# A change to a kernel

A Trainium2 kernel in raw Bass. Each change is traced through the code before it is run; then its result is given, and at the end why.

## The inputs

From the reference program:

~~~python
D_MODEL = 1024
BATCH = 1
SEQ = 512
DEPTH = 1
GRID_W = 64
CTX_LEN = 256
N_MIXERS = 4
EPS = 1e-6
N_MOD = 6
FNET_GROUPS = 4
FNET_GROUP_DIM = D_MODEL // FNET_GROUPS
NA_HEADS = 16
NA_HEAD_DIM = D_MODEL // NA_HEADS
NA_WIN_ROWS = 8
NA_WIN_COLS = 16
SG_CHUNK = 128
SG_GROUPS = 4
SG_DIM = D_MODEL
SG_GROUP_DIM = SG_DIM // SG_GROUPS
ATT_HEADS = 16
ATT_KV_HEADS = 4
ATT_GROUP = ATT_HEADS // ATT_KV_HEADS
ATT_HEAD_DIM = D_MODEL // ATT_HEADS
ATT_Q_BLOCK = 128
ROPE_THETA = 10000.0
FFN_DIM = 2816
FFN_CONV = 3
MIX_WIDTH = D_MODEL
RWKV_WIDTH = MIX_WIDTH // 2
POOL_WIDTH = MIX_WIDTH - RWKV_WIDTH
HEAD_SIZE = 64
N_HEADS = RWKV_WIDTH // HEAD_SIZE
D_DECAY_LORA = max(32, int(round(1.8 * RWKV_WIDTH ** 0.5 / 32)) * 32)
D_AAA_LORA = max(32, int(round(1.8 * RWKV_WIDTH ** 0.5 / 32)) * 32)
D_GATE_LORA = max(32, int(round(0.6 * RWKV_WIDTH ** 0.8 / 32)) * 32)
POOL_WINDOWS = (2, 4, 8, 16)
N_POOL_GROUPS = len(POOL_WINDOWS)
RWKV_COLS = sum(SPLIT_SIZES[:6])
def setup_inputs(seed=0):
    out = dict(first_inputs(seed))
    for name, value in second_inputs(seed + 1).items():
        if name != "x":
            out[name + "_2"] = value
    return out
def setup_inputs(seed=0):
    import zlib
    import numpy as np
    out = dict(_drawn_inputs(seed))
    spreads = {}
    factors = {'b_mod': 4.217,
     'g_norm_mix': 8.0,
     'g_norm_ffn': 7.515,
     'b_ffn_conv': 38.191,
     'w_lora_up_2': 7.835,
     'a0_2': 4.908,
     'ln_b_2': 8.0,
     'k_k_2': 3.08}
    for name, (base, spread) in spreads.items():
        noise = np.random.default_rng([zlib.crc32(name.encode()), seed]).standard_normal(out[name].shape)
        drawn = base * np.exp(spread * noise) if base else spread * noise
        out[name] = jnp.asarray(drawn.astype(out[name].dtype))
    for name, factor in factors.items():
        out[name] = (out[name] * factor).astype(out[name].dtype)
    return out
~~~

## The kernel

This version passes the check below. Parts that the changes do not touch are left out, as marked.

~~~python
from contextlib import ExitStack
import numpy as np
import concourse.bass as bass
from concourse import mybir
P = 128
T = 512
D = 1024
KT = D // P
F = 2816
FT = F // P
TT_ = T // P
FG = 256
NCOS = T // 2 + 2
NSIN = T // 2
NF = NCOS + NSIN
RW = 512
HS = 64
PAIRS = RW // P
CH = 64
NCH = T // CH
NCP = NCH // 2
EPS = 1e-6
GN_EPS = 64e-5
L2_EPS = 1e-12
KAPPA = float(np.exp(-0.5))
WINDOWS = (2, 4, 8, 16)
PADW = 16
LEVELS = (1, 2, 4, 8, 16, 32)
IN_STARTS_RW = [1536, 1600] + [s + P * p for p in range(PAIRS) for s in (512, 0, 1024)]
IN_STARTS = IN_STARTS_RW + [1696 + P * g for g in range(len(WINDOWS))]
U_DFT = 0
U_FNET = 1
U_UP0 = U_FNET + KT
# ... lines 34 to 36 left out
U_IN = U_DN1 + FT
U_OUT = U_IN + len(IN_STARTS)
U_UP2 = U_OUT + KT
U_DN2 = U_UP2 + 2 * FT
NU = U_DN2 + FT
RING = 4
AHEAD = 3
VEC = {}
NVEC = 0
# ... lines 46 to 51 left out
NCONST = 3 * P + len(WINDOWS) * PADW
NMASK = 4 * P + len(LEVELS) * P + P
INVERT = range(2, len(LEVELS) + 1)
LAST = len(LEVELS)
def fnet_bank(m):
    return 6 if m == 0 else (m - 1) % 4
class Buffers:
    def __init__(self, bank, MB, MK, TT, T, U, X, AA, BT, KT, VT, MT, GH, S, RP, y, ysq, OV, sd):
        self.bank, self.MB, self.MK, self.TT, self.T = bank, MB, MK, TT, T
        self.U, self.X, self.AA, self.BT, self.KT, self.VT = U, X, AA, BT, KT, VT
        self.MT, self.GH, self.S, self.RP, self.y, self.ysq, self.OV, self.sd = MT, GH, S, RP, y, ysq, OV, sd
def _per_level(inner, outer):
    return [x.format(n=n) for n in INVERT for x in inner + (outer if n < LAST else [])]
PE_STEPS = (["tA", "tB", "tK", "tV"] + [f"L{i}" for i in range(NCP)] + [f"K{i}" for i in range(NCP)] + ["t1a", "t1b"]
# ... lines 66 to 68 left out
VE_STEPS = (["tB"] + [f"L{i}" for i in range(NCP)] + [f"K{i}" for i in range(NCP)] + ["D1a", "D1b", "t1b"]
# ... lines 70 to 72 left out
AC_STEPS = (["tA", "tK", "tV", "t1a"] + _per_level(["U{n}a", "U{n}b"], ["t{n}a"])
            + ["AV", "GHa", "OV", "sq", "sd", "affine"])
PO_STEPS = [f"X{n}" for n in INVERT]
def at(steps, pair, name):
    return pair // 2 * len(steps) + steps.index(name) + 1
LAG = 14
def in_turns(pair_program, closing):
    def lane(q):
        for p in range(q, PAIRS, 2):
            yield from pair_program(p)
    even, odd, after_even = lane(0), lane(1), closing()
    for _ in range(LAG):
        next(even)
    for _ in even:
        next(odd)
    for _ in odd:
        next(after_even, None)
    for _ in after_even:
        pass
def build(nc, a_vec, a_const, a_mask, a_x, a_xt, a_cs, a_wmod, a_w, a_lora, a_pool, out):
    f32, f32r = mybir.dt.float32, mybir.dt.float32r
    ACT = mybir.ActivationFunctionType
    ALU = mybir.AluOpType
    MUL, ADD, SUB, MAX = ALU.mult, ALU.add, ALU.subtract, ALU.max
    with ExitStack() as ctx:
        lo_edge = (nc.sbuf_base + 63) // 64 * 64
        place = [lo_edge]
        def reserve(n_floats):
            o = place[0]
            place[0] += (4 * n_floats + 31) // 32 * 32
            return o
        def view(name, shape, offset, dt=f32):
            return nc.alloc_sbuf_tensor_at(name, shape, dt, offset=offset)
        def fresh(name, shape, dt=f32):
            return view(name, shape, reserve(int(np.prod(shape[1:]))), dt)
        raw = fresh("raw", [P, RING, D])
        o_whi, o_wlo = reserve(RING * D), reserve(RING * D)
        w_hi = view("w_hi", [P, RING, D], o_whi, f32r)
        w_lo = view("w_lo", [P, RING, D], o_wlo, f32r)
        xT = fresh("xT", [P, KT, T])
        o_act = reserve(2 * KT * T)
        act_hi = view("act_hi", [P, KT, T], o_act, f32r)
        act_lo = view("act_lo", [P, KT, T], o_act + 4 * KT * T, f32r)
        o_hid = reserve(2 * FT * T)
        hid_hi = view("hid_hi", [P, FT * T], o_hid, f32r)
        hid_lo = view("hid_lo", [P, FT * T], o_hid + 4 * FT * T, f32r)
        o_misc = reserve(3 * D)
        o_acc = reserve(D)
        sumsq = fresh("sumsq", [P, T])
        o_rstd = reserve(T)
        rstd = view("rstd", [P, T], o_rstd)
        vec = fresh("vec", [P, NVEC])
        const = fresh("const", [P, NCONST])
# ... lines 126 to 128 left out
        ident, ones, bones = const[:, 0:P], const[:, P:2 * P], const[:, 2 * P:3 * P]
        inv_count = const[:, 3 * P:]
        c_silu, gain, sh_dc = small[:, 0:8], small[:, 8:16], small[:, 16:24]
        x_ss, gain2, one_minus_ka, g_both = small[:, 24:28], small[:, 28:36], small[:, 36:40], small[:, 40:48]
        y_dc = small[:, 48:56]
        def v(name, i=0, n=1):
            return vec[:, VEC[name] + i:VEC[name] + i + n]
        def mod(which, m):
            return mods[:, which * KT + m:which * KT + m + 1]
        SH1, SC1, GT1, SH2, SC2, GT2 = range(6)
# ... lines 139 to 146 left out
        sq_buf = view("sq_buf", [P, KT, T], o_hid)
        sq_mid = view("sq_mid", [P, KT, T], o_hid + 4 * KT * T)
        wm_ring = view("wm_ring", [P, 3, D], o_misc)
        mod_acc = view("mod_acc", [P, D], o_acc)
        junk = view("junk", [P, D], o_hid + 4 * FT * T + 4 * TT_ * (D + NF))
        g_buf = view("g_buf", [P, 2, T], o_misc)
        u_buf = view("u_buf", [P, 2, T], o_misc + 4 * 2 * T)
        t_buf = view("t_buf", [P, 2, T], o_hid + 4 * 8 * T)
        a_buf = view("a_buf", [P, 2, T], o_hid + 4 * 10 * T)
        o_tb = o_misc + 4 * 4 * T
        def tiles(name, first, n=1):
            return view(name, [P, n, T], o_hid + 4 * T * first)
        rAR = view("rAR", [P, 2, PAIRS, T], o_hid)
# ... lines 160 to 175 left out
        def half_set(n, **places):
            def w(name, shape):
                return view(f"{name}{n}", shape, places[name])
            return Buffers(
                MB=w("MB", [P, NCP, 4, P]), MK=w("MK", [P, NCP, 4, P]), TT=w("TT", [P, NCP, 2, P]),
                T=w("T", [P, NCP, 2, P]), U=w("U", [P, NCP, 2, P]), X=w("X", [P, NCP, 2, P]), AA=w("AA", [P, NCP, 2, P]),
                BT=w("BT", [P, T]), KT=w("KT", [P, T]), VT=w("VT", [P, T]),
                MT=w("MT", [P, NCH, P]), GH=w("GH", [P, 2, 2 * NCP, HS]),
                S=view(f"S{n}", [P, NCH, P], places["U"]), RP=view(f"RP{n}", [P, T], places["X"]),
                y=view(f"y{n}", [P, T], places["BT"]), ysq=view(f"ysq{n}", [P, T], places["VT"]),
                OV=view(f"OV{n}", [P, T], places["AA"]), sd=view(f"sd{n}", [P, T], places["AA"] + 4 * T), bank=4 * n)
        t4 = 4 * T
        sets = [half_set(0, MB=o_act, MK=o_act + 4 * t4, MT=o_act + 8 * t4, GH=o_act + 10 * t4, TT=o_hid + 32 * t4, T=o_hid + 34 * t4, U=o_hid + 36 * t4,
                         X=o_hid + 38 * t4, AA=o_hid + 40 * t4, BT=o_act + 12 * t4, KT=o_act + 13 * t4, VT=o_act + 14 * t4),
                half_set(1, MB=o_whi, MK=o_whi + 4 * t4, MT=o_wlo + 2 * t4, GH=o_wlo, TT=o_wlo + 6 * t4, T=o_wlo + 4 * t4, U=o_hid + 42 * t4,
                         X=o_misc, AA=o_misc + 2 * t4, BT=o_misc + 4 * t4, KT=o_act + 15 * t4, VT=o_rstd)]
# ... lines 192 to 195 left out
        ps = ctx.enter_context(nc.psum_tensor("ps", [P, 8, T], f32))
        sems = {}
        def sem(name):
            if name not in sems:
                sems[name] = ctx.enter_context(nc.semaphore(name))
            return sems[name]
        raw_full = [sem(f"raw_full{i}") for i in range(RING)]
        wm_full = [sem(f"wm_full{i}") for i in range(3)]
        hi_done, lo_done = sem("hi_done"), sem("lo_done")
        unit_used = sem("unit_used")
        for n in ("loaded_vec", "loaded_const", "loaded_cs", "loaded_xt", "loaded_lora", "loaded_masks"):
# ... lines 207 to 210 left out
        def step_waits(eng, p):
            def on(sems_, steps):
                return lambda name: eng.wait_ge(sems_[p % 2], at(steps, p, name))
            return on(tensor_step, PE_STEPS), on(vector_step, VE_STEPS), on(scalar_step, AC_STEPS), on(pool_step, PO_STEPS)
        def ffn_sems(s):
            return {n: sem(f"f{s}_{n}") for n in ("gate_read", "act_in", "silu", "val_read", "hid", "hid_hi", "hid_lo", "c1", "c2",
                                                  "down_tile", "x_new", "nx_hi", "nx_sq", "nx_lo", "nx_sum", "stat", "sd", "rstd")}
        @block.sync
        def _(sp):
            sp.dma_start(vec[:, :], a_vec).then_inc(sem("loaded_vec"), 16)
            for t in range(TT_):
                sp.dma_start(x_tok[:, t, :], a_x[t * P:(t + 1) * P, :]).then_inc(sem(f"loaded_x{t}"), 16)
            sp.dma_start(cs_raw[:, :, :], a_cs).then_inc(sem("loaded_cs"), 16)
            sp.dma_start(const[:, :], a_const).then_inc(sem("loaded_const"), 16)
            def load_unit(u, slot, turn):
                sp.dma_start(raw[:, slot, :], a_w[u]).then_inc(raw_full[slot], 16)
            def load_wm(i):
                if i >= 3:
                    sp.wait_ge(sem("wm_used"), i - 2)
                sp.dma_start(wm_ring[:, i % 3, :], a_wmod[i]).then_inc(wm_full[i % 3], 16)
            u = 0
            for i in range(6 * KT):
                load_wm(i)
                if i == 3:
                    sp.dma_start(xT[:, :, :], a_xt).then_inc(sem("loaded_xt"), 16)
                if i in (10, 16, 17, 18) or (i > 19 and i % 3 == 0):
                    if u >= RING:
                        sp.wait_ge(lo_done, u - RING + 1)
                    load_unit(u, u % RING, 0)
                    u += 1
            def load_through(first, last):
                n = first
                while n % RING and n < last:
                    sp.wait_ge(lo_done, n - RING + 1)
                    load_unit(n, n % RING, 0)
                    n += 1
                turns = (last - n) // RING
                if turns > 1:
                    with sp.Fori(0, turns) as i:
                        for j in range(RING):
                            sp.wait_ge(lo_done, i * RING + (n + j - RING + 1))
                            sp.dma_start(raw[:, j, :], a_w[bass.ds(i * RING + (n + j), 1)].rearrange("a p n -> p (a n)")).then_inc(raw_full[j], 16)
                    n += turns * RING
                while n < last:
                    sp.wait_ge(lo_done, n - RING + 1)
                    load_unit(n, n % RING, 0)
                    n += 1
            load_through(u, U_UP0 + 8)
            sp.wait_ge(sem("mod_mm"), 6)
            sp.dma_start(lora[:, :, :], a_lora[:, 0:2, :]).then_inc(sem("loaded_lora"), 16)
            sp.dma_start(g_lora[:, :], a_lora[:, 2, :]).then_inc(sem("loaded_lora"), 16)
            sp.dma_start(w_pool[:, :, :], a_pool).then_inc(sem("loaded_lora"), 16)
            load_through(U_UP0 + 8, U_OUT + 2)
            sp.wait_ge(sem("za_read"), PAIRS)
            sp.wait_ge(ffn_sems(1)["stat"], 1)
            sp.dma_start(mask4[:, :], a_mask[:, 0:4 * P]).then_inc(sem("loaded_masks"), 16)
            sp.dma_start(mask_lv[:, :, :], a_mask[:, 4 * P:].rearrange("p (l t) -> p l t", t=P)).then_inc(sem("loaded_masks"), 16)
            load_through(U_OUT + 2, NU)
            for m in range(KT):
                sp.wait_ge(sem("y_out"), m + 1)
                sp.dma_start(out[m * P:(m + 1) * P, :], act_out[:, m, :]).then_inc(sem("stored"), 16)
            sp.wait_ge(sem("stored"), 16 * KT)
        @block.gpsimd
        def _(pool):
            def low(u, slot):
                pool.wait_ge(hi_done, u + 1)
                nc.gpsimd.tensor_tensor(w_lo[:, slot, :], raw[:, slot, :], w_hi[:, slot, :].bitcast(f32), SUB).then_inc(lo_done, 1)
            def low_through(first, last):
                assert first % RING == 0
                with pool.Fori(0, (last - first) // RING) as i:
                    for j in range(RING):
                        low(i * RING + (first + j), j)
                for u in range(first + (last - first) // RING * RING, last):
                    low(u, u % RING)
# ... lines 285 to 287 left out
                def step(ins):
                    n_chain[0] += 1
                    ins.then_inc(sem("pool_chain"), 1)
                    pool.wait_ge(sem("pool_chain"), n_chain[0])
# ... lines 292 to 317 left out
                def did(name, ins):
                    n_step[p % 2] += 1
                    assert at(PO_STEPS, p, name) == n_step[p % 2]
                    ins.then_inc(pool_step[p % 2], 1)
                yield
                yield
                def joining(n):
                    if n == 2:
                        ve_did(f"L{NCP - 1}")
                    else:
                        pe_did(f"U{n - 1}b")
                    for c in range(NCP):
                        ins = nc.gpsimd.tensor_tensor(b.X[:, c, :, :], b.MB[:, c, 0:2, :], mask_lv[:, n - 1:n, :].to_broadcast([P, 2, P]), MUL)
                        if c < NCP - 1:
                            n_chain[0] += 1
                            ins.then_inc(sem("pool_chain"), 1)
                    did(f"X{n}", ins)
# ... lines 335 to 346 left out
            def closing():
                nonlocal u_next
                for name in ("GHb", "Nb", f"S{NCH - 2}", f"S{NCH - 2}"):
                    yield
                    pool.wait_ge(tensor_step[1], at(PE_STEPS, PAIRS - 1, name))
                    low(u_next, u_next % RING)
                    u_next += 1
# ... lines 354 to 360 left out
        def _(act):
            def after(s, n):
                act.wait_ge(s, n)
            def high(u, slot, turn, first=False):
                act.wait_ge(raw_full[slot], 16 * (turn + 1))
                if not first:
                    act.wait_ge(unit_used, u - RING + 1)
                nc.scalar.activation(w_hi[:, slot, :], raw[:, slot, :], ACT.Copy).then_inc(hi_done, 1)
            def high_n(u):
                if u < NU:
                    high(u, u % RING, u // RING, u < RING)
            n_chain = [0]
            def chain(ins):
                n_chain[0] += 1
                ins.then_inc(a_chain, 1)
                act.wait_ge(a_chain, n_chain[0])
# ... lines 377 to 390 left out
                after(sem("seq_mm"), m + 1)
# ... lines 392 to 401 left out
                after(sem("chan_mm"), t + 1)
# ... lines 403 to 405 left out
            def squares(s_new, s_sq, m, dst, ready=None):
                after(s_new, m + 1)
                if ready is not None:
                    after(*ready)
                nc.scalar.activation(dst, xT[:, m, :], ACT.Square).then_inc(s_sq, 1)
            for m in range(KT):
                high_n(U_FNET + m + AHEAD)
                squares(sem("x0_new"), sem("x0_sq"), m, sumsq[:, :] if m == 0 else sq_buf[:, m, :])
            def root(s_stat, s_sd):
                after(s_stat, 1)
                nc.scalar.activation(rstd[:, :], ps[:, 6, :], ACT.Sqrt, bias=v("eps"), scale=1.0 / D).then_inc(s_sd, 1)
            root(sem("x0_stat"), sem("x0_sd"))
            for m in range(KT):
# ... lines 419 to 423 left out
                nc.scalar.activation(act_hi[:, m, :], a_buf[:, m % 2, :], ACT.Copy).then_inc(sem("a_hi"), 1)
            def ffn(stage, u_up, u_dn):
                s = ffn_sems(stage)
                def up_pair(i, first):
                    for q in range(2):
                        j = 2 * i + q
                        for h in range(2):
                            off = u_up + 2 * q + h + AHEAD
                            high(4 * i + off, off % RING, i + off // RING)
                        if stage == 0:
                            act.wait_ge(unit_used, u_up + 2 * j + 1)
                            if not first:
                                act.wait_ge(s["hid_lo"], j - 1)
                            nc.scalar.activation(g_buf[:, q, :], ps[:, 2 * q, :], ACT.Identity, bias=b_conv(j), scale=tap(1, j)).then_inc(s["c1"], 1)
                        act.wait_ge(s["act_in"], j + 1)
                        nc.scalar.activation(g_buf[:, q, :], g_buf[:, q, :], ACT.Silu).then_inc(s["silu"], 1)
                        act.wait_ge(s["hid"], j + 1)
                        nc.scalar.activation(hid_hi[:, bass.ds(j * T, T)], g_buf[:, q, :], ACT.Copy).then_inc(s["hid_hi"], 1)
                up_pair(0, True)
                with act.Fori(1, FT // 2) as i:
                    up_pair(i, False)
                for kt in range(FT):
                    high_n(u_dn + kt + AHEAD)
            def b_conv(j):
                return vec[:, bass.ds(VEC["b_conv"] + j, 1)]
            def tap(k, j):
                return vec[:, bass.ds(VEC["conv"] + k * FT + j, 1)]
            def next_input(s, m, g):
                after(s["x_new"], m + 1)
                nc.scalar.activation(act_hi[:, m, :], xT[:, m, :], ACT.Copy, scale=v(g, m)).then_inc(s["nx_hi"], 1)
                nc.scalar.activation(sumsq[:, :] if m == 0 else sq_buf[:, m, :], xT[:, m, :], ACT.Square).then_inc(s["nx_sq"], 1)
            after(sem("wm_used"), 6 * KT)
            ffn(0, U_UP0, U_DN0)
            s0 = ffn_sems(0)
            after(sem("g_both"), 1)
            for m in range(KT):
                after(s0["x_new"], m + 1)
                nc.scalar.activation(act_hi[:, m, :], xT[:, m, :], ACT.Copy, scale=g_both[:, m:m + 1]).then_inc(s0["nx_hi"], 1)
                nc.scalar.activation(sumsq[:, :] if m == 0 else sq_buf[:, m, :], xT[:, m, :], ACT.Square).then_inc(s0["nx_sq"], 1)
                nc.scalar.activation(sq_mid[:, m, :], xT[:, m, :], ACT.Square, scale=v("g_mid", m)).then_inc(s0["nx_sq"], 1)
            after(s0["stat"], 1)
            nc.scalar.activation(sumsq[:, :], ps[:, 6, :], ACT.Sqrt, bias=v("eps"), scale=1.0 / D).then_inc(s0["sd"], 1)
            after(sem("mid_ms"), 1)
            nc.scalar.activation(rstd[:, :], rstd[:, :], ACT.Sqrt).then_inc(sem("mid_sd"), 1)
            ffn(1, U_UP1, U_DN1)
            s1 = ffn_sems(1)
# ... lines 470 to 502 left out
                def did(name, ins):
                    n_step[p % 2] += 1
                    assert at(AC_STEPS, p, name) == n_step[p % 2], name
                    ins.then_inc(scalar_step[p % 2], 1)
                def copy(name, dst, bank, *pattern, **sizes):
                    pe_did(name)
                    src = ps[:, b.bank + bank, :]
                    did(name, nc.scalar.activation(dst, src.rearrange(*pattern, **sizes) if pattern else src, ACT.Copy))
                def squares_out(name, dst, half, bank):
                    copy(name, dst[:, slice(0, 2) if half == "a" else slice(2, 4), :, :], bank, "q (c h t) -> q c h t", c=2, h=2)
# ... lines 513 to 546 left out
            def mix_hi(p):
                nc.scalar.activation(act_hi[:, p, :], rG[:, p, :], ACT.Copy).then_inc(sem("mix_hi"), 1)
            def pool_hi(g):
                after(sem("pool_mm"), g + 1)
                nc.scalar.activation(act_hi[:, PAIRS + g, :], ps[:, g, :], ACT.Copy, scale=v("pool_scale", g)).then_inc(sem("pool_hi"), 1)
# ... lines 552 to 586 left out
        def _(ve):
            after = ve.wait_ge
            count = {}
            def chain(ins, name=None):
                s = v_chain if name is None else sem(name)
                count[name] = count.get(name, 0) + 1
                ins.then_inc(s, 1)
                ve.wait_ge(s, count[name])
            def tt(o, a, b, op, name=None):
                chain(nc.vector.tensor_tensor(o, a, b, op), name)
            def stt(o, a, s, b, op0, op1, name=None):
                chain(nc.vector.scalar_tensor_tensor(o, a, s, b, op0, op1), name)
            def tsc(o, a, s1, s2, op0, op1, name=None):
                chain(nc.vector.tensor_scalar(o, a, s1, s2, op0, op1), name)
            after(sem("x_sd"), 1)
# ... lines 602 to 607 left out
            after(sem("c_silu"), 1)
            def wm(i):
                vv, k = divmod(i, KT)
                after(wm_full[i % 3], 16 * (i // 3 + 1))
                if k == 0:
                    if vv:
                        after(sem("mod_mm"), vv)
                    tsc(mod_acc[:, :], wm_ring[:, i % 3, :], c_silu[:, 0:1], None, MUL, ALU.bypass, "wm_used")
                else:
                    stt(mod_acc[:, :], wm_ring[:, i % 3, :], c_silu[:, k:k + 1], mod_acc[:, :], MUL, ADD, "wm_used")
            def mod_out(vv):
                after(sem("mod_mm"), vv + 1)
                tt(mods[:, vv * KT:(vv + 1) * KT], ps[:, 7, vv * KT:(vv + 1) * KT], v("b_mod", vv * KT, KT), ADD, "mod_read")
            for vv in (SH1, SC1):
                for k in range(KT):
                    wm(vv * KT + k)
                mod_out(vv)
            stt(gain, mods[:, SC1 * KT:(SC1 + 1) * KT], 1.0, v("g_mix", 0, KT), ADD, MUL)
            tsc(sh_dc, mods[:, SH1 * KT:(SH1 + 1) * KT], float(T), None, MUL, ALU.bypass)
            after(sem("y_raw"), 2 * KT)
# ... lines 628 to 634 left out
            def f_low(t):
                after(sem("f_hi"), t + 1)
                tt(act_lo[:, t, :], f_buf[:, t % 2, :], act_hi[:, t, :].bitcast(f32), SUB, "f_lo")
# ... lines 638 to 664 left out
            def inverse(s_sd, name):
                after(s_sd, 1)
                ve.wait_ge(s_sd, 1)
                chain(nc.vector.reciprocal(rstd[:, :], rstd[:, :]), name)
            inverse(sem("x0_sd"), "x0_rstd")
            def a_low(m):
                after(sem("a_hi"), m + 1)
                tt(act_lo[:, m, :], a_buf[:, m % 2, :], act_hi[:, m, :].bitcast(f32), SUB, "a_lo")
# ... lines 673 to 676 left out
                if m:
                    a_low(m - 1)
            a_low(KT - 1)
            for k in range(KT):
                wm(GT2 * KT + k)
            def ffn(stage, u_up):
                s = ffn_sems(stage)
                def tap(k, j):
                    return vec[:, bass.ds(VEC["conv"] + k * FT + j, 1)]
                def up_pair(i, first):
                    for q in range(2):
                        j = 2 * i + q
                        gate, val, g, u_ = ps[:, 2 * q, :], ps[:, 2 * q + 1, :], g_buf[:, q, :], u_buf[:, q, :]
                        if stage == 0:
                            ve.wait_ge(s["c1"], j + 1)
                            nc.vector.scalar_tensor_tensor(g[:, 1:T], gate[:, 0:T - 1], tap(0, j), g[:, 1:T], MUL, ADD).then_inc(s["c2"], 1)
                            ve.wait_ge(s["c2"], j + 1)
                            nc.vector.scalar_tensor_tensor(g[:, 0:T - 1], gate[:, 1:T], tap(2, j), g[:, 0:T - 1], MUL, ADD).then_inc(s["act_in"], 1)
                            ve.wait_ge(s["silu"], j + 1)
                            ve.wait_ge(unit_used, u_up + 2 * j + 2)
                            nc.vector.tensor_tensor(g, val, g, MUL).then_inc(s["hid"], 1)
                        else:
                            ve.wait_ge(unit_used, u_up + 2 * j + 1)
                            if not first:
                                ve.wait_ge(s["hid_lo"], j - 1)
                            nc.vector.tensor_tensor(g, gate, rstd[:, :], MUL).then_inc(s["act_in"], 1)
                            ve.wait_ge(unit_used, u_up + 2 * j + 2)
                            nc.vector.tensor_tensor(u_, val, rstd[:, :], MUL).then_inc(s["val_read"], 1)
                            ve.wait_ge(s["silu"], j + 1)
                            ve.wait_ge(s["val_read"], j + 1)
                            nc.vector.tensor_tensor(g, g, u_, MUL).then_inc(s["hid"], 1)
                        ve.wait_ge(s["hid_hi"], j + 1)
                        nc.vector.tensor_tensor(hid_lo[:, bass.ds(j * T, T)], g, hid_hi[:, bass.ds(j * T, T)].bitcast(f32), SUB).then_inc(s["hid_lo"], 1)
                up_pair(0, True)
                if stage == 0:
                    mod_out(GT2)
                if stage == 1:
                    ve.wait_ge(ffn_sems(0)["sd"], 1)
                    chain(nc.vector.reciprocal(sumsq[:, :], sumsq[:, :]))
                    for m in range(KT):
                        stt(xT[:, m, :], xT[:, m, :], v("g_mid", m), sumsq[:, :], MUL, MUL)
                with ve.Fori(1, FT // 2) as i:
                    up_pair(i, False)
                ve.wait_ge(s["hid_lo"], FT)
            def next_x(stage, scale, g):
                s, f = ffn_sems(stage), f"f{stage}_"
                gains = g_both if stage == 0 else None if g is None else v(g, 0, KT)
                def low(m):
                    after(s["nx_hi"], m + 1)
                    stt(act_lo[:, m, :], xT[:, m, :], gains[:, m:m + 1], act_hi[:, m, :].bitcast(f32), MUL, SUB, f + "nx_lo")
                for m in range(KT):
                    after(s["down_tile"], m + 1)
                    stt(xT[:, m, :], ps[:, m, :], mod(GT2, m) if scale is None else scale, xT[:, m, :], MUL, ADD, f + "x_new")
                    if gains is not None and m:
                        low(m - 1)
                if gains is not None:
                    low(KT - 1)
                if stage == 0:
                    for m in range(1, KT):
                        after(s["nx_sq"], 2 * m + 1)
                        tt(sumsq[:, :], sumsq[:, :], sq_buf[:, m, :], ADD, f + "nx_sum")
                    for m in range(1, KT):
                        after(s["nx_sq"], 2 * m + 2)
                        tt(sq_mid[:, 0, :], sq_mid[:, 0, :], sq_mid[:, m, :], ADD, "mid_sum")
                    after(s["sd"], 1)
                    tsc(rstd[:, :], ps[:, 6, :], EPS / D, EPS * EPS, MUL, ADD)
                    after(sem("mid_stat"), 1)
                    stt(rstd[:, :], ps[:, 7, :], 1.0 / D, rstd[:, :], MUL, ADD, "mid_ms")
                    after(sem("mid_sd"), 1)
                    chain(nc.vector.reciprocal(rstd[:, :], rstd[:, :]), f + "rstd")
                    return
                for m in range(1, KT):
                    after(s["nx_sq"], m + 1)
                    tt(sumsq[:, :], sumsq[:, :], sq_buf[:, m, :], ADD, f + "nx_sum")
                inverse(s["sd"], f + "rstd")
# ... lines 752 to 760 left out
            def shifted(i, dst):
                after(unit_used, U_IN + i + 1)
                pad = pads[:, i % 2, :]
                tt(pad[:, 1:T + 1], ps[:, i % 4, :], rstd[:, :], MUL)
                tt(diff[:, :], pad[:, 0:T], pad[:, 1:T + 1], SUB)
                stt(dst, diff[:, :], v("mu", i), pad[:, 1:T + 1], MUL, ADD, "in_read")
# ... lines 767 to 803 left out
                def did(name, ins):
                    n_step[p % 2] += 1
                    assert at(VE_STEPS, p, name) == n_step[p % 2], name
                    ins.then_inc(vector_step[p % 2], 1)
                def bank(k, n=1):
                    return ps[:, b.bank + k, :]
                def bank4(k):
                    return bank(k).rearrange("q (c h t) -> q c h t", c=2, h=2)
# ... lines 812 to 883 left out
            def mix_lo(p):
                after(sem("mix_hi"), p + 1)
                tt(act_lo[:, p, :], rG[:, p, :], act_hi[:, p, :].bitcast(f32), SUB, "mix_lo")
            def pool_lo(g):
                after(sem("pool_hi"), g + 1)
                stt(act_lo[:, PAIRS + g, :], ps[:, g, :], v("pool_scale", g), act_hi[:, PAIRS + g, :].bitcast(f32), MUL, SUB, "pool_lo")
            def closing():
# ... lines 891 to 899 left out
                yield
                ve.wait_ge(tensor_step[1], at(PE_STEPS, PAIRS - 1, "Nb"))
                pool_lo(3)
            in_turns(pair, closing)
# ... lines 904 to 919 left out
        def _(pe):
            after = pe.wait_ge
            def three(o, wh, wl, xh, xl, start, stop):
                nc.tensor.matmul(o, wh, xh, start=start, stop=False)
                nc.tensor.matmul(o, wh, xl, start=False, stop=False)
                return nc.tensor.matmul(o, wl, xh, start=False, stop=stop)
            def blk(slot, b):
                return w_hi[:, slot, b * P:(b + 1) * P], w_lo[:, slot, b * P:(b + 1) * P]
            def mod_columns(vv):
                after(sem("wm_used"), KT * (vv + 1))
                for m in range(KT):
                    last = nc.tensor.matmul(ps[:, 7, vv * KT + m:vv * KT + m + 1], mod_acc[:, m * P:(m + 1) * P], ones[:, 0:1], start=True, stop=True)
                last.then_inc(sem("mod_mm"), 1)
            after(sem("cs_lo"), 1)
            for m in range(KT):
# ... lines 935 to 937 left out
                for bank, c0, n in ((b, 0, NCOS), (b + 1, NCOS, NSIN)):
                    for k in range(TT_):
                        after(sem("xn_lo"), k + 1)
                        w = slice(k * D + m * P, k * D + (m + 1) * P)
                        x = slice(k * NF + c0, k * NF + c0 + n)
                        last = three(ps[:, bank, 0:n], xn_hi[:, w], xn_lo[:, w], cs_hi[:, x], cs_lo[:, x], k == 0, k == TT_ - 1)
                last.then_inc(sem("seq_mm"), 1)
            after(sem("loaded_const"), 16)
            mod_columns(SH1)
            mod_columns(SC1)
            after(lo_done, U_DFT + 1)
            for t in range(KT):
# ... lines 950 to 954 left out
                for f, c0, n in ((0, 0, NCOS), (1, NCOS, NSIN)):
                    for kk in range(2):
                        x = slice((2 * g + kk) * NF + c0, (2 * g + kk) * NF + c0 + n)
                        last = three(ps[:, b + f, 0:n], *blk(0, 4 * f + 2 * kk + mm), y_hi[:, x], y_lo[:, x], kk == 0, kk == 1)
                last.then_inc(sem("chan_mm"), 1)
            after(sem("chan_mm"), KT)
            pe.sem_inc(unit_used, 1)
            def unit_by_output(u, slot, bank, ready=None):
                after(lo_done, u + 1)
                for k in range(KT):
                    if ready is not None:
                        after(ready, k + 1)
                    last = three(ps[:, bank, :], *blk(slot, k), act_hi[:, k, :], act_lo[:, k, :], k == 0, k == KT - 1)
                last.then_inc(unit_used, 1)
            for m in range(KT):
                if m >= 4:
                    after(sem("x0_new"), m - 3)
                unit_by_output(U_FNET + m, (U_FNET + m) % RING, fnet_bank(m), sem("f_lo") if m == 0 else None)
                if m == 2:
                    mod_columns(GT1)
                if m == 5:
                    mod_columns(SH2)
            mod_columns(SC2)
            def stat(s_sum, n, s_stat, bank=6, sums=sumsq[:, :]):
                after(s_sum, n)
                nc.tensor.matmul(ps[:, bank, :], ones, sums, start=True, stop=True).then_inc(s_stat, 1)
            stat(sem("x0_sum"), KT - 1, sem("x0_stat"))
            def ffn(stage, u_up, u_dn, ready, mid):
                s = ffn_sems(stage)
                def up_pair(i, first):
                    for q in range(2):
                        j = 2 * i + q
                        for h in range(2):
                            off = u_up + 2 * q + h
                            if not first:
                                if stage == 0:
                                    pe.wait_ge(s["act_in"] if h == 0 else s["hid"], j - 1)
                                else:
                                    pe.wait_ge(s["act_in"] if h == 0 else s["val_read"], j - 1)
                            unit_by_output(4 * i + off, off % RING, 2 * q + h, ready if first and q == 0 and h == 0 else None)
                        if first and q == 0:
                            mid()
                up_pair(0, True)
                with pe.Fori(1, FT // 2) as i:
                    up_pair(i, False)
                def down(kt, u, slot, x, start, stop, signal=True):
                    after(lo_done, u + 1)
                    after(s["hid_lo"], kt + 1)
                    for m in range(KT):
                        last = three(ps[:, m, :], *blk(slot, m), hid_hi[:, x], hid_lo[:, x], start, stop)
                    last.then_inc(unit_used, 1)
                after(lo_done, u_dn + 1)
                for m in (4, 5, 6, 7, 0, 1, 2, 3):
                    if m == 0:
                        after(s["hid"], FT)
                    last = three(ps[:, m, :], *blk(u_dn % RING, m), hid_hi[:, 0:T], hid_lo[:, 0:T], True, False)
                last.then_inc(unit_used, 1)
                for kt in range(1, 4):
                    down(kt, u_dn + kt, (u_dn + kt) % RING, slice(kt * T, (kt + 1) * T), False, False)
                with pe.Fori(1, (FT - 2) // 4) as i:
                    for j in range(4):
                        down(4 * i + j, 4 * i + (u_dn + j), (u_dn + j) % RING, bass.ds((4 * i + j) * T, T), False, False)
                after(lo_done, u_dn + FT)
                after(s["hid_lo"], FT)
                for m in range(KT):
                    for kt in (FT - 2, FT - 1):
                        x = slice(kt * T, (kt + 1) * T)
                        last = three(ps[:, m, :], *blk((u_dn + kt) % RING, m), hid_hi[:, x], hid_lo[:, x], False, kt == FT - 1)
                    last.then_inc(s["down_tile"], 1)
                after(s["down_tile"], KT)
                pe.sem_inc(unit_used, 2)
            ffn(0, U_UP0, U_DN0, sem("a_lo"), lambda: mod_columns(GT2))
            s0, s1, s2 = (ffn_sems(i) for i in range(3))
            def mid_stats():
                after(s0["x_new"], KT)
                stat(s0["nx_sum"], KT - 1, s0["stat"])
                stat(sem("mid_sum"), KT - 1, sem("mid_stat"), 7, sq_mid[:, 0, :])
# ... lines 1032 to 1070 left out
                def did(name, ins):
                    n_step[p % 2] += 1
                    assert at(PE_STEPS, p, name) == n_step[p % 2], name
                    ins.then_inc(tensor_step[p % 2], 1)
                def bank(k):
                    return ps[:, b.bank + k, :]
# ... lines 1077 to 1100 left out
                def systems(half):
                    c0 = 0 if half == "a" else 2
                    return [(c, h, slice(((c - c0) * 2 + h) * P, ((c - c0) * 2 + h + 1) * P)) for c in (c0, c0 + 1) for h in range(2)]
                def flip(n, k0):
                    for k, half in enumerate("ab"):
                        ve_did(f"D{n}{half}")
                        for c, h, o in systems(half):
                            last = nc.tensor.transpose(bank(k0 + k)[:, o], b.TT[:, c, h, :], ident)
                        did(f"t{n}{half}", last)
# ... lines 1110 to 1227 left out
def _columns(a):
    return np.asarray(a).reshape(-1, P).T
def _by_output(w):
    return w.reshape(KT, P, -1, P).transpose(2, 1, 0, 3).reshape(-1, P, D)
# ... lines 1232 to 1250 left out
def kernel(**inputs):
# ... lines 1252 to 1265 left out
    def gated(a, b):
        return np.stack([_by_output(a), _by_output(b)], 1).reshape(-1, P, D)
# ... lines 1268 to 1286 left out
    args = [nc.dram_tensor(k, a.shape, mybir.dt.from_np(a.dtype), kind="ExternalInput").ap() for k, a in arrays.items()]
    result = nc.dram_tensor("result", (D, T), mybir.dt.float32, kind="ExternalOutput").ap()
# ... lines 1289 to 1292 left out
~~~

## The check

Each version is built for the chip and then run in the instruction-level simulator with its race detector on. The run must end, and the outputs must be finite and agree with the reference within bounds. A version can fail by a data race, a semaphore race, a deadlock, NaN or inf, wrong values, a read of memory that it has not written, or a refusal by the build. The simulator fills memory that was never written with NaN and refuses most reads of bytes that still belong to an earlier tile.

## Change 1, to the kernel above

~~~diff
--- before.py
+++ after.py
@@ -54,7 +54,17 @@
 INVERT = range(2, len(LEVELS) + 1)
 LAST = len(LEVELS)
 def fnet_bank(m):
-    return 6 if m == 0 else (m - 1) % 4
+    return (m + 6) % 7
+def wm_places():
+    last, turns, res = {}, {}, []
+    for i in range(6 * KT):
+        n = i % 7 if i < 2 * KT else (i - 2 * KT) % 7 if i < 5 * KT else 11 + i % 4
+        if n > 2 and 2 * KT <= i < 5 * KT:
+            n += 4
+        turns[n] = turns.get(n, 0) + 1
+        res.append((n, turns[n], last.get(n)))
+        last[n] = i
+    return res
 class Buffers:
     def __init__(self, bank, MB, MK, TT, T, U, X, AA, BT, KT, VT, MT, GH, S, RP, y, ysq, OV, sd):
         self.bank, self.MB, self.MK, self.TT, self.T = bank, MB, MK, TT, T
@@ -109,7 +119,8 @@
         o_whi, o_wlo = reserve(RING * D), reserve(RING * D)
         w_hi = view("w_hi", [P, RING, D], o_whi, f32r)
         w_lo = view("w_lo", [P, RING, D], o_wlo, f32r)
-        xT = fresh("xT", [P, KT, T])
+        o_x = reserve(KT * T)
+        xT = view("xT", [P, KT, T], o_x)
         o_act = reserve(2 * KT * T)
         act_hi = view("act_hi", [P, KT, T], o_act, f32r)
         act_lo = view("act_lo", [P, KT, T], o_act + 4 * KT * T, f32r)
@@ -118,8 +129,9 @@
         hid_lo = view("hid_lo", [P, FT * T], o_hid + 4 * FT * T, f32r)
         o_misc = reserve(3 * D)
         o_acc = reserve(D)
-        sumsq = fresh("sumsq", [P, T])
-        o_rstd = reserve(T)
+        o_sums = reserve(2 * T)
+        sumsq = view("sumsq", [P, T], o_sums)
+        o_rstd = o_sums + 4 * T
         rstd = view("rstd", [P, T], o_rstd)
         vec = fresh("vec", [P, NVEC])
         const = fresh("const", [P, NCONST])
@@ -147,7 +159,11 @@
         sq_buf = view("sq_buf", [P, KT, T], o_hid)
         sq_mid = view("sq_mid", [P, KT, T], o_hid + 4 * KT * T)
         wm_ring = view("wm_ring", [P, 3, D], o_misc)
+        wm_early = view("wm_early", [P, 4, D], o_x)
+        wm_mid = view("wm_mid", [P, 4, D], o_hid + 4 * FT * T)
+        wm_late = view("wm_late", [P, 4, D], o_hid + 4 * (FT * T - 4 * D))
         mod_acc = view("mod_acc", [P, D], o_acc)
+        mod_acc2 = view("mod_acc2", [P, D], o_sums)
         junk = view("junk", [P, D], o_hid + 4 * FT * T + 4 * TT_ * (D + NF))
         g_buf = view("g_buf", [P, 2, T], o_misc)
         u_buf = view("u_buf", [P, 2, T], o_misc + 4 * 2 * T)
@@ -200,7 +216,13 @@
                 sems[name] = ctx.enter_context(nc.semaphore(name))
             return sems[name]
         raw_full = [sem(f"raw_full{i}") for i in range(RING)]
-        wm_full = [sem(f"wm_full{i}") for i in range(3)]
+        wm_full = [sem(f"wm_full{i}") for i in range(15)]
+        wm_place = wm_places()
+        def wm_buf(n):
+            tensor, first = ((wm_ring, 0), (wm_early, 3), (wm_mid, 7), (wm_late, 11))[0 if n < 3 else (n + 1) // 4]
+            return tensor[:, n - first, :]
+        def acc_of(vv):
+            return mod_acc2[:, :] if vv == SC1 else mod_acc[:, :]
         hi_done, lo_done = sem("hi_done"), sem("lo_done")
         unit_used = sem("unit_used")
         for n in ("loaded_vec", "loaded_const", "loaded_cs", "loaded_xt", "loaded_lora", "loaded_masks"):
@@ -213,8 +235,10 @@
                 return lambda name: eng.wait_ge(sems_[p % 2], at(steps, p, name))
             return on(tensor_step, PE_STEPS), on(vector_step, VE_STEPS), on(scalar_step, AC_STEPS), on(pool_step, PO_STEPS)
         def ffn_sems(s):
-            return {n: sem(f"f{s}_{n}") for n in ("gate_read", "act_in", "silu", "val_read", "hid", "hid_hi", "hid_lo", "c1", "c2",
-                                                  "down_tile", "x_new", "nx_hi", "nx_sq", "nx_lo", "nx_sum", "stat", "sd", "rstd")}
+            names = ["act_in", "silu", "hid", "hid_hi", "hid_lo", "down_tile", "x_new", "nx_sq", "nx_sum", "stat", "sd", "rstd"]
+            names += ["c1", "c2"] if s == 0 else ["val_read"]
+            names += ["nx_hi", "nx_lo"] if s < 2 else []
+            return {n: sem(f"f{s}_{n}") for n in names}
         @block.sync
         def _(sp):
             sp.dma_start(vec[:, :], a_vec).then_inc(sem("loaded_vec"), 16)
@@ -225,17 +249,26 @@
             def load_unit(u, slot, turn):
                 sp.dma_start(raw[:, slot, :], a_w[u]).then_inc(raw_full[slot], 16)
             def load_wm(i):
-                if i >= 3:
-                    sp.wait_ge(sem("wm_used"), i - 2)
-                sp.dma_start(wm_ring[:, i % 3, :], a_wmod[i]).then_inc(wm_full[i % 3], 16)
-            u = 0
-            for i in range(6 * KT):
+                n, _, before = wm_place[i]
+                if before is not None:
+                    sp.wait_ge(sem("wm_used"), before + 1)
+                sp.dma_start(wm_buf(n), a_wmod[i]).then_inc(wm_full[n], 16)
+            for i in range(2 * KT):
                 load_wm(i)
-                if i == 3:
+            load_unit(0, 0, 0)
+            u = 1
+            for i in range(2 * KT, 5 * KT):
+                if i == 2 * KT + 3:
+                    sp.wait_ge(sem("seq_mm"), KT)
+                load_wm(i)
+                if i == 2 * KT + 6:
+                    sp.wait_ge(sem("wm_used"), 2 * KT)
                     sp.dma_start(xT[:, :, :], a_xt).then_inc(sem("loaded_xt"), 16)
-                if i in (10, 16, 17, 18) or (i > 19 and i % 3 == 0):
-                    if u >= RING:
-                        sp.wait_ge(lo_done, u - RING + 1)
+                    while u < RING:
+                        load_unit(u, u % RING, 0)
+                        u += 1
+                if i > 2 * KT + 6 and (i - 2 * KT) % 3 == 1:
+                    sp.wait_ge(lo_done, u - RING + 1)
                     load_unit(u, u % RING, 0)
                     u += 1
             def load_through(first, last):
@@ -255,12 +288,18 @@
                     sp.wait_ge(lo_done, n - RING + 1)
                     load_unit(n, n % RING, 0)
                     n += 1
-            load_through(u, U_UP0 + 8)
+            sp.wait_ge(sem("chan_mm"), KT)
+            for i in range(5 * KT, 5 * KT + 4):
+                load_wm(i)
+            load_through(u, U_UP0 + 7)
+            for i in range(5 * KT + 4, 6 * KT):
+                load_wm(i)
+            load_through(U_UP0 + 7, U_UP0 + 20)
             sp.wait_ge(sem("mod_mm"), 6)
             sp.dma_start(lora[:, :, :], a_lora[:, 0:2, :]).then_inc(sem("loaded_lora"), 16)
             sp.dma_start(g_lora[:, :], a_lora[:, 2, :]).then_inc(sem("loaded_lora"), 16)
             sp.dma_start(w_pool[:, :, :], a_pool).then_inc(sem("loaded_lora"), 16)
-            load_through(U_UP0 + 8, U_OUT + 2)
+            load_through(U_UP0 + 20, U_OUT + 2)
             sp.wait_ge(sem("za_read"), PAIRS)
             sp.wait_ge(ffn_sems(1)["stat"], 1)
             sp.dma_start(mask4[:, :], a_mask[:, 0:4 * P]).then_inc(sem("loaded_masks"), 16)
@@ -452,7 +491,7 @@
                 after(s["x_new"], m + 1)
                 nc.scalar.activation(act_hi[:, m, :], xT[:, m, :], ACT.Copy, scale=v(g, m)).then_inc(s["nx_hi"], 1)
                 nc.scalar.activation(sumsq[:, :] if m == 0 else sq_buf[:, m, :], xT[:, m, :], ACT.Square).then_inc(s["nx_sq"], 1)
-            after(sem("wm_used"), 6 * KT)
+            after(sem("wm_used"), 5 * KT)
             ffn(0, U_UP0, U_DN0)
             s0 = ffn_sems(0)
             after(sem("g_both"), 1)
@@ -608,19 +647,22 @@
             after(sem("c_silu"), 1)
             def wm(i):
                 vv, k = divmod(i, KT)
-                after(wm_full[i % 3], 16 * (i // 3 + 1))
+                n, turn, _ = wm_place[i]
+                acc = acc_of(vv)
+                after(wm_full[n], 16 * turn)
                 if k == 0:
-                    if vv:
+                    if vv > SC1:
                         after(sem("mod_mm"), vv)
-                    tsc(mod_acc[:, :], wm_ring[:, i % 3, :], c_silu[:, 0:1], None, MUL, ALU.bypass, "wm_used")
+                    tsc(acc, wm_buf(n), c_silu[:, 0:1], None, MUL, ALU.bypass, "wm_used")
                 else:
-                    stt(mod_acc[:, :], wm_ring[:, i % 3, :], c_silu[:, k:k + 1], mod_acc[:, :], MUL, ADD, "wm_used")
+                    stt(acc, wm_buf(n), c_silu[:, k:k + 1], acc, MUL, ADD, "wm_used")
             def mod_out(vv):
                 after(sem("mod_mm"), vv + 1)
                 tt(mods[:, vv * KT:(vv + 1) * KT], ps[:, 7, vv * KT:(vv + 1) * KT], v("b_mod", vv * KT, KT), ADD, "mod_read")
             for vv in (SH1, SC1):
                 for k in range(KT):
                     wm(vv * KT + k)
+            for vv in (SH1, SC1):
                 mod_out(vv)
             stt(gain, mods[:, SC1 * KT:(SC1 + 1) * KT], 1.0, v("g_mix", 0, KT), ADD, MUL)
             tsc(sh_dc, mods[:, SH1 * KT:(SH1 + 1) * KT], float(T), None, MUL, ALU.bypass)
@@ -677,8 +719,6 @@
                 if m:
                     a_low(m - 1)
             a_low(KT - 1)
-            for k in range(KT):
-                wm(GT2 * KT + k)
             def ffn(stage, u_up):
                 s = ffn_sems(stage)
                 def tap(k, j):
@@ -709,13 +749,17 @@
                         nc.vector.tensor_tensor(hid_lo[:, bass.ds(j * T, T)], g, hid_hi[:, bass.ds(j * T, T)].bitcast(f32), SUB).then_inc(s["hid_lo"], 1)
                 up_pair(0, True)
                 if stage == 0:
+                    for i in range(1, 4):
+                        for k in range(3 * i - 3, min(3 * i, KT)):
+                            wm(GT2 * KT + k)
+                        up_pair(i, False)
                     mod_out(GT2)
                 if stage == 1:
                     ve.wait_ge(ffn_sems(0)["sd"], 1)
                     chain(nc.vector.reciprocal(sumsq[:, :], sumsq[:, :]))
                     for m in range(KT):
                         stt(xT[:, m, :], xT[:, m, :], v("g_mid", m), sumsq[:, :], MUL, MUL)
-                with ve.Fori(1, FT // 2) as i:
+                with ve.Fori(4 if stage == 0 else 1, FT // 2) as i:
                     up_pair(i, False)
                 ve.wait_ge(s["hid_lo"], FT)
             def next_x(stage, scale, g):
@@ -927,8 +971,10 @@
                 return w_hi[:, slot, b * P:(b + 1) * P], w_lo[:, slot, b * P:(b + 1) * P]
             def mod_columns(vv):
                 after(sem("wm_used"), KT * (vv + 1))
+                if vv:
+                    after(sem("mod_read"), vv)
                 for m in range(KT):
-                    last = nc.tensor.matmul(ps[:, 7, vv * KT + m:vv * KT + m + 1], mod_acc[:, m * P:(m + 1) * P], ones[:, 0:1], start=True, stop=True)
+                    last = nc.tensor.matmul(ps[:, 7, vv * KT + m:vv * KT + m + 1], acc_of(vv)[:, m * P:(m + 1) * P], ones[:, 0:1], start=True, stop=True)
                 last.then_inc(sem("mod_mm"), 1)
             after(sem("cs_lo"), 1)
             for m in range(KT):
@@ -942,8 +988,9 @@
                         x = slice(k * NF + c0, k * NF + c0 + n)
                         last = three(ps[:, bank, 0:n], xn_hi[:, w], xn_lo[:, w], cs_hi[:, x], cs_lo[:, x], k == 0, k == TT_ - 1)
                 last.then_inc(sem("seq_mm"), 1)
-            after(sem("loaded_const"), 16)
-            mod_columns(SH1)
+                if m == KT // 2:
+                    after(sem("loaded_const"), 16)
+                    mod_columns(SH1)
             mod_columns(SC1)
             after(lo_done, U_DFT + 1)
             for t in range(KT):
@@ -967,8 +1014,8 @@
                     last = three(ps[:, bank, :], *blk(slot, k), act_hi[:, k, :], act_lo[:, k, :], k == 0, k == KT - 1)
                 last.then_inc(unit_used, 1)
             for m in range(KT):
-                if m >= 4:
-                    after(sem("x0_new"), m - 3)
+                if m == KT - 1:
+                    after(sem("x0_new"), 1)
                 unit_by_output(U_FNET + m, (U_FNET + m) % RING, fnet_bank(m), sem("f_lo") if m == 0 else None)
                 if m == 2:
                     mod_columns(GT1)
@@ -992,10 +1039,14 @@
                                 else:
                                     pe.wait_ge(s["act_in"] if h == 0 else s["val_read"], j - 1)
                             unit_by_output(4 * i + off, off % RING, 2 * q + h, ready if first and q == 0 and h == 0 else None)
-                        if first and q == 0:
+                        if first and q == 0 and stage > 0:
                             mid()
                 up_pair(0, True)
-                with pe.Fori(1, FT // 2) as i:
+                if stage == 0:
+                    for i in range(1, 4):
+                        up_pair(i, False)
+                    mid()
+                with pe.Fori(4 if stage == 0 else 1, FT // 2) as i:
                     up_pair(i, False)
                 def down(kt, u, slot, x, start, stop, signal=True):
                     after(lo_done, u + 1)
~~~

### Trace

1. Hunks in order.
- `fnet_bank`: now `(m + 6) % 7`, giving banks 6,0,1,2,3,4,5,6. `wm_places` is new.
- xT at `o_x`; sumsq and rstd share `o_sums`.
- New views: wm_early over xT, wm_mid at the start of hid_lo, wm_late at the end of hid_hi, mod_acc2 over sumsq+rstd.
- `wm_full` grows to 15 semaphores; `wm_buf` and `acc_of` are new; `ffn_sems` loses names.
- SP: new load order for the 48 mod pieces, xT and the units, with the last eight pieces around `load_through(u, U_UP0 + 7)`.
- ACT: waits `wm_used` 40 instead of 48 before ffn(0).
- VE: `wm` uses places; SC1 has its own accumulator; the GT2 pieces move between up_pairs 0 to 3; Fori starts at 4 in stage 0.
- PE: `mod_columns` waits `mod_read`; SH1 columns run inside the sequence loop; the x0_new wait occurs only at m=7; `mid()` follows up_pair(3).

2. Banks of the eight fnet products. Could m=4..6, in banks 3,4,5, write over unread channel results? `unit_by_output` for m=0 waits `f_lo` up to 8. Each f_lo follows `after(sem("f_hi"), t + 1)`, and f_hi follows `chan_mm`, as far as the printed lines show. m=7 reuses bank 6 after x0_new ≥ 1, which is the reading of m=0. The stat into bank 6 waits x0_sum 7, and square 7 waits x0_new 8. Bank 7 stays with the mod columns.

3. Place indices. i=0..15 use n=i%7 (0..6). i=16,17,18 use 0,1,2; i=19 uses 3+4=7; i=22 uses 10; i=23 uses 0. i=40..43 use 11..14, and i=44..47 use 11..14 again. `wm_buf`: (n+1)//4 is 1 for 3..6, 2 for 7..10 and 3 for 11..14. All are in range, and turns and predecessors are counted per place.

4. xT overlay. wm_early takes 4·1024 floats and xT takes 8·512, so they are equal. The xT DMA waits `wm_used` 16, so VE has finished reading every early piece. mod_acc2 takes 1024 floats, equal to sumsq+rstd. PE's reading of it ends with mod_mm 2, before the GT1 columns and before any x0 square writes sumsq.

5. wm_mid. i=19 is the first of its loads and stands behind `sp.wait_ge(sem("seq_mm"), KT)`. The views for xn_lo and y are in left-out lines, so their exact bytes cannot be confirmed. wm_late begins at float 11264−4096=7168, which is hid_hi tile j=14. ACT writes that tile only after `hid` ≥ 15, while VE reads the last GT2 piece before up_pair(3) (j=6,7). That order holds.

6. mod_columns with `mod_read`. SC1 waits mod_read 1. VE runs both wm groups without waiting on mod_mm, then mod_out(SH1) after mod_mm 1, which PE gives at m=4. No cycle there. For SH2 and SC2 the mod_out calls are in left-out VE lines, so they are not judged.

7. SP's unit counter. U_FNET=1 and KT=8, so U_UP0=9. Unit 0 loads after the first 16 pieces. Units 1..3 load at i=22. Then `(i - 2 * KT) % 3 == 1` beyond 22 holds for i=23,26,29,32,35,38, loading units 4..9. So u=10. Unit 9 waits lo_done 6, which unit 5 supplies; its high half needs unit_used 2, from fnet m=0. This progresses.

8. Next on SP: chan_mm 8, then pieces 40..43 with no predecessor. `load_through(10, 16)` loads 10 and 11; then n=12 and turns=(16−12)//4=1, so the Fori is skipped, and the last while loads 12..15. Unit 16 = U_UP0+7 is not loaded here.

9. Then SP runs `for i in range(5 * KT + 4, 6 * KT): load_wm(i)`. The waits are `before + 1`: i=44 waits wm_used 41, i=45 waits 42, i=46 waits 43, i=47 waits 44. Only afterwards does `load_through(U_UP0 + 7, ...)` load unit 16. Can wm_used reach 44 without unit 16?

10. VE supplies wm_used through its chain, one per `wm`, so 44 means wm(43), which is GT2 with k=3. The loop's `range(3 * i - 3, min(3 * i, KT))` gives k=0,1,2 at i=1, then `up_pair(1, False)`, then k=3,4,5 at i=2. So wm(43) is behind the whole of up_pair(1), and wm_used stands at 43 while up_pair(1) runs.

11. VE's up_pair(1) begins at j=2 with `ve.wait_ge(s["c1"], j + 1)`, that is c1 ≥ 3. ACT gives that increment in its own up_pair(1), q=0. ACT's code before it is `off = u_up + 2 * q + h + AHEAD` and `high(4 * i + off, off % RING, i + off // RING)`. With i=1, q=0, h=0: off=9+0+0+3=12, unit 16, slot 0, turn 1+3=4. `act.wait_ge(raw_full[slot], 16 * (turn + 1))` is raw_full[0] ≥ 80.

12. Slot 0 has had units 0, 4, 8 and 12, so raw_full[0] is 64. The fifth increment comes only from unit 16. ACT's earlier up_pair(0) asked for units 12,13,14,15, all loaded, so the machine does get this far. Pieces 44, 45 and 46 are issued once k=0,1,2 are consumed; piece 47 waits at 43 of 44.

13. The cycle: SP waits at load_wm(47) for wm_used 44; VE waits in up_pair(1) for c1 3; ACT waits for raw_full[0] 80; the load of unit 16 is behind SP's wait. Could another line load unit 16 or raise c1? The only loads into `raw` are `load_unit` and the Fori in `load_through`, both on SP. c1 is raised only by ACT's Identity activation, which follows the two `high` calls in program order. The skill's page on PSUM calls the ScalarE and VectorE queues strict FIFO, so neither passes its blocked instruction. No timing dependence remains.

14. Remaining places. PE's static trips 1..3 and Fori from 4 match VE's counts. PE's mid() needs wm_used 48 before up_pair(4), and VE would give it before up_pair(3). ACT's weaker wait of 40 covers wm_ring, since the GT2 pieces no longer live there. The removed `ffn_sems` names have no printed user at the stages lacking them.

15. Ranking. No printed line shows a race before this point; the hidden overlays for wm_mid and the hidden mod_out positions are only possible troubles. The wait of piece 47 on piece 43, placed before unit U_UP0+7 is loaded, closes a four-link cycle on every schedule. The forecast is that the run stops in the first feed-forward stage, at the second pair of hidden tiles, with SP, ACT and VE waiting on each other.

Verdict before the run: it deadlocks (chance of passing: 4 in 100).

### Result

The version deadlocked.

~~~text
DeadlockException: Deadlock detected!
simulate(): machine quiescent with 43 timeline(s) still parked — deadlock:
  core 0 I-2211: parked on SemWait { wait: SyncWait { sync_type: semaphore, id: 200, ant_name: Some("f0_c1"), wait_mode: sem_ge_imm, wait_value: Some(3), wait_reg: None }, receive_overhead_ns: 7 }
  core 0 I-266: parked on SemWait { wait: SyncWait { sync_type: semaphore, id: 142, ant_name: Some("wm_used"), wait_mode: sem_ge_imm, wait_value: Some(44), wait_reg: None }, receive_overhead_ns: 0 }
  core 0 I-4410: parked on SemWait { wait: SyncWait { sync_type: semaphore, id: 120, ant_name: Some("lo_done"), wait_mode: sem_ge_imm, wait_value: Some(17), wait_reg: None }, receive_overhead_ns: 29 }
[cut]
~~~

## Trying a fix

Step 13 found this cycle. I-266 waits for wm_used 44, piece 47's wait; I-2211 waits for f0_c1 3; I-4410's lo_done 17 needs unit 16. The message is cut. VE's and ACT's pair 1 needs units 16 to 19, so all four must precede pieces 44 to 47.

~~~diff
--- before.py
+++ after.py
@@ -292,8 +292,8 @@
             for i in range(5 * KT, 5 * KT + 4):
                 load_wm(i)
-            load_through(u, U_UP0 + 7)
+            load_through(u, U_UP0 + 11)
             for i in range(5 * KT + 4, 6 * KT):
                 load_wm(i)
-            load_through(U_UP0 + 7, U_UP0 + 20)
+            load_through(U_UP0 + 11, U_UP0 + 20)
             sp.wait_ge(sem("mod_mm"), 6)
             sp.dma_start(lora[:, :, :], a_lora[:, 0:2, :]).then_inc(sem("loaded_lora"), 16)
~~~

Unit 19 waits for lo_done 16, which pair 0 supplies. Pair 1 then has units 16 to 19, and wm_used reaches 44, releasing piece 47. Units 20 to 28 follow, enough for pairs 2 and 3 and mod_mm 6. The first load_through now runs a two-turn Fori, with unchanged slots and counts. The remaining risk is a race hidden by the deadlock, likely in the overlays or banks of left-out lines. Chance of passing: 82 in 100.

The patched version passed the check.

The pass confirms the cure in the simulator; the patched version was not run on a chip. "All four must precede pieces 44 to 47" is too strong: pieces 44 to 46 wait for 41 to 43, which VE gives before up_pair(1), so piece 47 alone had to follow. The patch gives up issuing those three ahead of units 16 to 19. VE taking k=3 before `up_pair(1, False)` would, by the code, also serve.

## Why change 1 failed

The rule comes from the code: each engine runs its own program in order, so a wait on SP holds every load behind it. Before the change, VE ran all eight GT2 pieces ahead of `ffn`, so no piece's wait depended on a pair of hidden tiles. By the code the failing version's waits would hang a chip too (not run).

The trace in hindsight. Steps 9 to 13 decided it, and they hold. ACT's link in step 13 rests on the code, since its wait is not printed. Step 2 rested partly on the unprinted raising of f_hi, and steps 5 and 6 left the hidden xn_lo overlay and mod_out positions open. The deadlock itself does not settle those doubts. The patched version keeps those lines and passed, which settles those doubts for the simulator only.

To carry over. When loads on one DMA-issuing engine are reordered, or the places where they are consumed move, check for each slot-reuse wait which increment meets it, and whether the consumer's program before that increment needs, directly or through another engine, a load that the issuer places behind the wait.
